# A change to a kernel

A Trainium2 kernel in raw Bass. Each change is traced through the code before it is run; then its result is given, and at the end why.

## The inputs

From the reference program:

~~~python
D_MODEL = 1024
BATCH = 1
SEQ = 1024
DEPTH = 1
DEC_BATCH = 8
DEC_SEQ = 16
PAST_LEN = 128
CHUNK = 64
Q_BLOCK = 128
HEAD_DIM = 64
SB_HEADS = 8
FOX_HEADS = 8
SB_WIDTH = SB_HEADS * HEAD_DIM
FOX_WIDTH = FOX_HEADS * HEAD_DIM
IN_WIDTH = 3 * SB_WIDTH + 3 * FOX_WIDTH + FOX_HEADS
N_GROUPS = 4
EXPERTS_PER_GROUP = 4
N_EXPERTS = N_GROUPS * EXPERTS_PER_GROUP
TOP_K = 2
EXPERT_HIDDEN = 256
N_MOD = 6
RMS_EPS = 1e-6
kernel_name = 'stickbreak_fox_hmoe_stream_step'
_drawn_inputs = setup_inputs
def setup_inputs(seed: int = 0) -> dict:
    key = jax.random.key(seed)
    ks = jax.random.split(key, 32)
    f32 = jnp.float32
    def nrm(k, shape, scale):
        return jax.random.normal(k, shape, f32) * scale
    d = D_MODEL
    return {
        'x_prompt': nrm(ks[0], (BATCH, SEQ, d), 1.0),
        'x_sample': nrm(ks[1], (DEC_BATCH, DEC_SEQ, d), 1.0),
        'cache_sb_k': nrm(ks[2], (DEPTH, DEC_BATCH, SB_HEADS, PAST_LEN, HEAD_DIM), 1.0),
        'cache_sb_v': nrm(ks[3], (DEPTH, DEC_BATCH, SB_HEADS, PAST_LEN, HEAD_DIM), 1.0),
        'cache_fox_k': nrm(ks[4], (DEPTH, DEC_BATCH, FOX_HEADS, PAST_LEN, HEAD_DIM), 1.0),
        'cache_fox_v': nrm(ks[5], (DEPTH, DEC_BATCH, FOX_HEADS, PAST_LEN, HEAD_DIM), 1.0),
        'cache_fox_logf': jax.nn.log_sigmoid(2.0 + nrm(ks[6], (DEPTH, DEC_BATCH, FOX_HEADS, PAST_LEN), 1.0)),
        'c_prompt': nrm(ks[7], (BATCH, d), 1.0),
        'c_sample': nrm(ks[8], (DEC_BATCH, d), 1.0),
        'w_ada': nrm(ks[9], (DEPTH, d, N_MOD * d), d ** -0.5),
        'b_ada': nrm(ks[10], (DEPTH, N_MOD * d), 0.01),
        'g_mix': 1.0 + nrm(ks[11], (DEPTH, d), 0.02),
        'w_in': nrm(ks[12], (DEPTH, d, IN_WIDTH), d ** -0.5),
        'b_f': 2.0 + nrm(ks[13], (DEPTH, FOX_HEADS), 0.1),
        'w_ba': nrm(ks[14], (DEPTH, SB_WIDTH, d), SB_WIDTH ** -0.5),
        'w_bb': nrm(ks[15], (DEPTH, FOX_WIDTH, d), FOX_WIDTH ** -0.5),
        'w_gate': nrm(ks[16], (DEPTH, d, 2 * d), d ** -0.5),
        'b_gate': nrm(ks[17], (DEPTH, 2 * d), 0.01),
        'w_out': nrm(ks[18], (DEPTH, d, d), d ** -0.5),
        'g_moe': 1.0 + nrm(ks[19], (DEPTH, d), 0.02),
        'w_rg': nrm(ks[20], (DEPTH, d, N_GROUPS), d ** -0.5),
        'b_rg': nrm(ks[21], (DEPTH, N_GROUPS), 0.01),
        'w_re': nrm(ks[22], (DEPTH, d, N_EXPERTS), d ** -0.5),
        'b_re': nrm(ks[23], (DEPTH, N_EXPERTS), 0.01),
        'w1': nrm(ks[24], (DEPTH, N_EXPERTS, d, EXPERT_HIDDEN), d ** -0.5),
        'w3': nrm(ks[25], (DEPTH, N_EXPERTS, d, EXPERT_HIDDEN), d ** -0.5),
        'w2': nrm(ks[26], (DEPTH, N_EXPERTS, EXPERT_HIDDEN, d), EXPERT_HIDDEN ** -0.5),
        'g_final': 1.0 + nrm(ks[27], (d,), 0.02),
    }
def setup_inputs(seed=0):
    import zlib
    import numpy as np
    out = dict(_drawn_inputs(seed))
    spreads = {}
    factors = {'b_gate': 22.662,
     'b_rg': 55.438,
     'b_re': 60.634,
     'g_final': 30.141,
     'g_mix': 2.779,
     'cache_fox_logf': 2.843,
     'g_moe': 3.749}
    for name, (base, spread) in spreads.items():
        noise = np.random.default_rng([zlib.crc32(name.encode()), seed]).standard_normal(out[name].shape)
        drawn = base * np.exp(spread * noise) if base else spread * noise
        out[name] = __import__('jax').numpy.asarray(drawn.astype(out[name].dtype))
    for name, factor in factors.items():
        out[name] = (out[name] * factor).astype(out[name].dtype)
    return out
~~~

## The kernel

This version passes the check below. Parts that the changes do not touch are left out, as marked.

~~~python
import concourse.bass as bass
from concourse import mybir
from contextlib import ExitStack
F32 = mybir.dt.float32
F32R = mybir.dt.float32r
BF16 = mybir.dt.bfloat16
I32 = mybir.dt.int32
ACT = mybir.ActivationFunctionType
ALU = mybir.AluOpType
AX = mybir.AxisListType.X
P = 128
D = 1024
KD = D // P
SEQ = 1024
NB, NQ, PAST = 8, 16, 128
T = SEQ + NB * NQ
TT = T // P
# ... lines 18 to 21 left out
PASTS = NB * PAST
SB_Q, SB_K, SB_V = 0, 512, 1024
FX_Q, FX_K, FX_V, FX_F = 1536, 2048, 2560, 3072
# ... lines 25 to 31 stand in the diff
    def __init__(self, sem, base=0):
        self.sem, self.base, self.n = sem, base, 0
    def inc(self, ins):
# ... lines 35 to 41 left out
def program(nc, x_prompt, x_sample, cache_sb_k, cache_sb_v, cache_fox_k, cache_fox_v, cache_fox_logf,
            c_prompt, c_sample, w_ada, b_ada, g_mix, w_in, b_f, w_ba, w_bb, w_gate, b_gate, w_out,
            g_moe, w_rg, b_rg, w_re, b_re, w1, w3, w2, g_final,
            y_prompt, y_sample, sbk_p, sbv_p, fxk_p, fxv_p, lf_p, sbk_s, sbv_s, fxk_s, fxv_s, lf_s):
    scratch = lambda name, shape, dt=F32: nc.dram_tensor(name, shape, dt, kind="Internal").ap()
    ada_d = scratch("ada_d", (6, NB + 1, D))
# ... lines 48 to 53 left out
    x1_d = scratch("x1_d", (T, D))
    h2_d = scratch("h2_d", (T, D))
    moe_d = scratch("moe_d", (T + P, D))
# ... lines 57 to 62 left out
        def sem(name):
            taken.append(nc.alloc_semaphore(f"{stage}_{name}"))
            return taken[-1]
        if stage != "all":
            ctx.callback(give_back)
        sb = lambda name, shape, dt=F32: ctx.enter_context(nc.sbuf_tensor(f"{stage}_{name}", shape, dt))
        return sb, sem
    with top:
        sb, sem = holder(top, "all")
        ident = sb("ident", [P, P])
# ... lines 73 to 77 left out
        G = top.enter_context(nc.psum_tensor("G", [P, 6, 512], F32))
        TB = top.enter_context(nc.psum_tensor("TB", [P, 2, 512], F32))
        def stage_pre(hhi, hlo, wvhi, wvlo, z):
            ctx = ExitStack()
            with ctx:
# ... lines 83 to 172 left out
                def _(pool):
# ... lines 174 to 176 left out
                    step.then_wait(pool, pool.affine_select(out=ident[:], in_=ident[:], compare_op=ALU.not_equal, fill=1.0, base=0,
# ... lines 178 to 181 left out
                def _(pe):
# ... lines 183 to 188 left out
                    pe.transpose(G[:, 5, 0:NV], vrow[:, :], ident[0:NV, 0:NV]).then_inc(vec_turned, 1)
# ... lines 190 to 202 left out
                    def turn_ada(n):
                        pe.wait_ge(ada_row, n + 1)
                        pe.transpose(TB[:, n % 2, P:2 * P], ada[n % 2][:], ident[:]).then_inc(ada_turned, 1)
# ... lines 206 to 383 left out
        def stage_project(hhi, hlo, wvhi, wvlo, z, first_q, first_in, last_gate, last_out, rows, cached, h_plain):
            ctx = ExitStack()
            with ctx:
                sb, sem = holder(ctx, "proj")
                right = lambda name, shape, dt=F32: ctx.enter_context(nc.sbuf_tensor(f"proj_{name}", shape, dt, side="right"))
                KH, TH = KD // 2, T // 2
                HC = TH // 2
                RAWS, RING, AHEAD = 3, 4, 3
                def block_of(name, **side):
                    with nc.sbuf_tensor(f"proj_{name}", [P, 2, KH, TH], F32, **side) as plain:
# ... lines 394 to 431 left out
                STEPS = [(p, m) for p in range(NP) for m in range(7)]
                NS = len(STEPS)
                part = lambda b, j, t: b[:, j * KH:(j + 1) * KH, t * TH:(t + 1) * TH]
# ... lines 435 to 449 left out
                def ready_before(s, i, half):
                    adds = copies = 0
                    first = s - STEPS[s][1]
# ... lines 453 to 461 left out
                SIGMOIDS = [(0, 1, 4), (1, 0, 5), (1, 1, 6), (0, 0, 7)]
# ... lines 463 to 469 left out
                def row(p, i):
                    return last_gate[:] if p == NP - 1 and i == 0 else rows[:, 2 * (p % 2) + i, :]
# ... lines 472 to 679 left out
                def _(act):
# ... lines 681 to 722 left out
                    def sigmoid(p, n):
                        i, half, step = SIGMOIDS[n]
# ... lines 725 to 759 left out
                def _(dve):
# ... lines 761 to 783 left out
                    def forget():
# ... lines 785 to 791 left out
                        for b in range(NB):
                            lo, new = SEQ + b * PAST, SEQ + PASTS + b * NQ
# ... lines 794 to 799 left out
                    def low_wide(c):
                        dve.wait_ge(wide_hi, c + 1)
                        flat = lambda b: b[:, 2 * c:2 * c + 2, :].rearrange("p k n -> p (k n)")
# ... lines 803 to 867 left out
        def stage_items(yhi, ylo, first_q, first_in, last_out, early, ada_raw):
            ctx = ExitStack()
            with ctx:
# ... lines 871 to 875 left out
                ks = [first_q[:, 1, :], sb("ks1", [P, T])[:]]
# ... lines 877 to 900 left out
                A_UNITS = [(r, half) for r in (2, 3, 4) for half in both]
# ... lines 902 to 974 left out
                def _(sp):
# ... lines 976 to 980 left out
                    def load_past(pr):
                        f, u, j = pr // PAIRS, pr % PAIRS, pr % 2
                        sp.dma_start(kc[j][:], kc_d[pr]).then_inc(kc_in[j], 16)
                        new = qk_d[8 * f + u, :, SEQ:T].rearrange("p (b i) -> p b i", i=NQ)
# ... lines 985 to 996 left out
                    def load_f(pr):
                        u, j = pr % PAIRS, pr % 2
                        for e in both:
                            h, row = 2 * u + e, fb[j][:, e, :]
# ... lines 1001 to 1013 left out
                    def load_a(n):
                        r, half = A_UNITS[n]
# ... lines 1016 to 1018 left out
                    def store_a(n):
                        r, half = A_UNITS[n]
                        sp.wait_ge(a_ready, n + 1)
                        for j in range(4):
                            col = half * 512 + j * P
# ... lines 1024 to 1070 left out
                def _(pe):
# ... lines 1072 to 1130 left out
                    def values(n):
# ... lines 1132 to 1157 left out
                        else:
                            for e in both:
                                pe.matmul(G[side_of[e], 4 + y % 2, 0:P], vt[j][:, TT - 1, side_of[e]], w[:, 2 + e, :], start=True, stop=False)
                            for b in range(NB):
                                new = slice(b * NQ, (b + 1) * NQ)
# ... lines 1163 to 1245 left out
                def _(dve):
# ... lines 1247 to 1297 left out
                    def modulate(n):
                        r, half = A_UNITS[n]
                        rows = slice(0, 3 * LO + NR)
                        row = a_row(n)[rows]
# ... lines 1302 to 1326 left out
        def stage_merge(yhi, ylo, mhi, mlo, oraw, early, q_place, owhi, owlo):
            ctx = ExitStack()
            with ctx:
# ... lines 1330 to 1336 left out
                sg = [q_place[:, j, :] for j in range(3)] + [sb("sg3", [P, T])[:]]
# ... lines 1338 to 1349 left out
                def _(sp):
# ... lines 1351 to 1354 left out
                    def load_gate(n):
                        if n >= 4:
                            sp.wait_ge(mix_lo, n // 2 - 1)
                        sp.dma_start(sg[n % 4][:], gate_d[n % 2 * KD + n // 2]).then_inc(sg_in[n % 4], 16)
# ... lines 1359 to 1395 left out
                def _(act):
                    def high(n):
# ... lines 1398 to 1400 left out
                        act.activation(whi[n % 4], wraw[n % 4], ACT.Copy).then_inc(w_hi, 1)
                    def split_out(chunks):
                        for c in chunks:
                            act.activation(owhi[:, 2 * c:2 * c + 2, 0:512], oraw[c][:], ACT.Copy).then_inc(o_hi, 1)
                    def high_mix(i):
                        act.wait_ge(mix_ready, i + 1)
                        act.activation(mhi[:, i, :], sg[2 * i % 4][:], ACT.Copy).then_inc(mix_hi, 1)
# ... lines 1408 to 1415 left out
                    for c in range(NC):
# ... lines 1417 to 1421 left out
                        act.activation(third(mhi[:, KD - 1], c), third(sg[(NU - 2) % 4], c), ACT.Copy).then_inc(third_hi, 1)
                    split_out(range(1, SPLIT))
                @block.vector
                def _(dve):
# ... lines 1426 to 1430 left out
                    def gate(n):
# ... lines 1432 to 1434 left out
                        dve.tensor_tensor(wide(sg[n % 4]), G[:, g:g + 3, 0:CH], wide(sg[n % 4]), ALU.mult).then_inc(m_ready, 1)
                    def low_mix(i):
                        dve.wait_ge(mix_hi, i + 1)
                        dve.tensor_tensor(mlo[:, i, :], sg[2 * i % 4][:], mhi[:, i, :].bitcast(F32), ALU.subtract).then_inc(mix_lo, 1)
# ... lines 1439 to 1446 left out
                    a, b = sg[(NU - 2) % 4], sg[(NU - 1) % 4]
# ... lines 1448 to 1463 left out
        class Values:
            def __init__(self, eng, table, top, first=None):
                self.eng, self.table, self.top, self.first, self.seen = eng, table, top, first, {}
            def __getitem__(self, n):
                if n == 0 and self.first is not None:
                    return self.first
                if n not in self.seen:
                    self.seen[n] = self.eng.value_load(self.table[0:1, n:n + 1], min_val=0, max_val=self.top)
# ... lines 1472 to 1481 stand in the diff
                    sp.dma_start(self.g2[1][i * NQ:(i + 1) * NQ, :], ada_d[5, i + 1:i + 2, :].to_broadcast([NQ, D])).then_inc(self.g2_in, 16)
                elif i == NB:
# ... lines 1484 to 1516 stand in the diff
        def stage_tail(mhi, mlo, gate_w, gate_b, gate_row, raw, tile_expert, tile_side, token, dest, share, whi, wlo, staged, first):
            ctx = ExitStack()
            with ctx:
# ... lines 1520 to 1530 left out
                x1 = [sb(f"x1{j}", [P, D]) for j in range(3)]
# ... lines 1532 to 1584 left out
                wv = w_out[0].rearrange("(k p) n -> p k n", p=P)
                NCH, SPLIT, LOW_SPLIT = 8, 2, 1
                NR = NB + 1
                rows_of = {r: (mod[:, r - 2, :], raw[r - 2][:].rearrange("p k n -> p (k n)")) for r in (2, 3, 4)}
                def chunk(b, c):
                    return b[:, 2 * (c % 4):2 * (c % 4) + 2, c // 4 * 512:(c // 4 + 1) * 512]
                def raw_chunk(c):
# ... lines 1592 to 1598 stand in the diff
                    return G[LO * j:LO * j + NR, 2, 0:256]
                @block.sync
                def _(sp):
                    def load_w(c):
                        sp.dma_start(raw_chunk(c), chunk(wv, c)).then_inc(w_in_[c % 4], 16)
                    def load_x(t):
# ... lines 1605 to 1607 left out
                        sp.dma_start(x1[t % 3][:], src).then_inc(x_in[t % 3], 16)
                    def load_mod(r, s):
# ... lines 1610 to 1612 left out
                        else:
                            if r - 2 >= LOW_SPLIT:
                                sp.wait_ge(w_lo, r - 1 - LOW_SPLIT)
                            for b in range(NB):
# ... lines 1617 to 1636 left out
                    for t in range(TT):
# ... lines 1638 to 1640 left out
                        sp.dma_start(x1_d[t * P:(t + 1) * P, :], x1[t % 3][:]).then_inc(x1_out[t % 3], 16)
# ... lines 1642 to 1653 left out
                    expert, side = Values(sp, tile_expert, NE - 1), Values(sp, tile_side, 1, 0)
# ... lines 1655 to 1662 left out
                def _(pool):
# ... lines 1664 to 1687 left out
                    part = Count(w_step)
                    pool.wait_ge(weights_known, 2)
                    part.then_wait(pool, pool.tensor_copy(wp[:, 0, :], flat_w))
                    part.then_wait(pool, pool.tensor_tensor(w_rest[:, 0, :], flat_w, wp[:, 0, :], ALU.subtract))
                    part.then_wait(pool, pool.tensor_copy(wp[:, 1, :], w_rest[:, 0, :]))
                    part.then_wait(pool, pool.tensor_tensor(w_rest[:, 1, :], w_rest[:, 0, :], wp[:, 1, :], ALU.subtract))
# ... lines 1694 to 1700 left out
                def _(pe):
                    def out(t, halves=(0, 1)):
                        for half in halves:
                            if t >= 2:
                                pe.wait_ge(gated, t - 1)
                            for k in range(KD):
                                if t < 2 and k % 2 == 0 and 4 * half + k // 2 >= LOW_SPLIT:
                                    pe.wait_ge(w_lo, 4 * half + k // 2 + 1 - LOW_SPLIT)
# ... lines 1709 to 1737 left out
                    def logit(t):
# ... lines 1739 to 1741 left out
                        pe.matmul(TB[:, 0, t * 32:t * 32 + NG + NE], strips[t % 2][:], pick[:, 0:NG + NE], start=True, stop=True).then_inc(logits, 1)
# ... lines 1743 to 1782 left out
                    pe.matmul(TB[:, 1, 256:256 + TT * NE], ones[:], M[:].rearrange("p t e -> p e t"), start=True, stop=True).then_inc(prefix, 1)
# ... lines 1784 to 1796 left out
                def _(act):
                    def high(c):
                        if c >= 4:
                            act.wait_ge(w_in_[c % 4], 16)
                        act.activation(chunk(whi, c), raw_chunk(c), ACT.Copy).then_inc(w_hi, 1)
                    def root(t):
                        act.wait_ge(x1_ready, t + 1)
                        act.activation(h2[t % 2][:], x1[t % 3][:], ACT.Square, accum_out=ss[:, t:t + 1]).then_inc(squared, 1)
                        act.wait_ge(squared, t + 1)
                        act.activation(ss[:, t:t + 1], ss[:, t:t + 1], ACT.Sqrt, bias=eps[:, 0:1], scale=1.0 / D).then_inc(rooted, 1)
                    def last_root():
# ... lines 1808 to 1813 left out
                        act.activation(h2[t % 2][:, 512:D], x1[t % 3][:, 512:D], ACT.Square, accum_out=ss[:, t:t + 1]).then_inc(squared, 1)
# ... lines 1815 to 1817 left out
                    def take(t):
# ... lines 1819 to 1821 left out
                        act.activation(h2T[t % 2][:], G[:, 4:6, :].rearrange("p c (k n) -> p (c k) n", n=P), ACT.Copy).then_inc(h2T_ready, 1)
                    def take_strip(t):
# ... lines 1824 to 1826 left out
                        act.activation(strips[t % 2][:], TB[:, 1, t % 2 * P:(t % 2 + 1) * P], ACT.Copy).then_inc(strip_taken, 1)
# ... lines 1828 to 1845 left out
                    for j in range(4):
                        act.activation(gate_row[LO * j:LO * j + NR, 0:256], gate_strip(j), ACT.Copy).then_inc(gate_taken, 1)
                    act.wait_ge(consts, 13)
                    act.wait_ge(tile_onehot, 1)
                    act.activation(to[:, :, 2, :], to[:, :, 0, :], ACT.Copy, scale=row_id[:, 0:1]).then_inc(row_onehot, 1)
                    for i in range(4):
                        if i % 2 == 0:
                            act.wait_ge(first.u_in[0][i // 2], 32)
                        act.activation(first_quarter(first.uhi, i), first_raw(i), ACT.Copy).then_inc(first.u_hi, 1)
                @block.vector
                def _(dve):
# ... lines 1857 to 1873 left out
                    def last_residual():
                        t = TT - 1
                        h, x = h2[t % 2], x1[t % 3]
                        dve.wait_ge(mod_in[2, 1], 16 * NB)
# ... lines 1878 to 1886 left out
                    def last_norm():
                        t = TT - 1
                        dve.wait_ge(mod_in[4, 1], 16 * NB)
                        dve.wait_ge(mod_in[3, 1], 16 * NB)
# ... lines 1891 to 1903 left out
                    def norm(t):
# ... lines 1905 to 1909 left out
                        dve.scalar_tensor_tensor(h2[t % 2][:], x1[t % 3][:], ss[:, t:t + 1], rows_of[4][0], ALU.mult, ALU.mult).then_inc(scaled, 1)
                    dve.tensor_reduce(pick[:], ident[:].rearrange("p (j n) -> p n j", n=LO), AX, ALU.add).then_inc(pick_ready, 1)
# ... lines 1912 to 1947 left out
                    flat = lambda X: X[:].rearrange("p t g j -> p t (g j)")
                    dve.tensor_tensor(M[:], flat(X1), flat(X2), ALU.add).then_inc(m_ready, 1)
# ... lines 1950 to 1978 left out
                    do(dve.tensor_tensor(DD[:], TB[:, 1, 0:TT * NE].rearrange("p (t e) -> p t e", e=NE), total[:].rearrange("p e t -> p t e"), ALU.add))
                    do(dve.scalar_tensor_tensor(DD[:], cnt[:].unsqueeze(1).to_broadcast([P, TT, NE]), float(P), DD[:], ALU.mult, ALU.add))
                    for c, X in enumerate((X1, X2)):
                        do(dve.tensor_tensor(flat(X), flat(X), DD[:], ALU.mult))
                        do(dve.tensor_reduce(sl[:, c, :], flat(X), AX, ALU.add))
# ... lines 1984 to 2001 left out
                    col = lambda bank, c: TB[:, bank, c * SLOT_TILES:(c + 1) * SLOT_TILES]
                    step.inc(dve.tensor_copy(te[:], col(0, 2)))
                    do(dve.tensor_scalar(te2[:], col(0, 0), spare[:, 1:2], spare[:, 0:1], ALU.mult, ALU.add))
                    dve.scalar_tensor_tensor(token, col(0, 1), float(P), te[:], ALU.mult, ALU.add).then_inc(token_ready, 1)
                    do(dve.tensor_tensor(te2[:], te2[:], te[:], ALU.add))
                    step.inc(dve.scalar_tensor_tensor(dest, col(0, 1), float(P), te2[:], ALU.mult, ALU.add))
                    dve.wait_ge(shared, 1)
                    do(dve.tensor_copy(share, col(1, 2)))
                    do(dve.tensor_tensor(share, col(1, 1), share, ALU.add))
                    do(dve.tensor_tensor(share, col(1, 0), share, ALU.add))
                    for i in range(2):
                        dve.wait_ge(first.u_hi, i + 1)
                        dve.tensor_tensor(first_quarter(first.ulo, i), first_raw(i), first_quarter(first.uhi, i).bitcast(F32),
                                          ALU.subtract).then_inc(first.u_lo, 1)
        def stage_experts(tile_expert, tile_side, tok, dest, share, first, last):
            ctx = ExitStack()
            with ctx:
                sb, sem = holder(ctx, "experts", first.taken)
                NT = SLOT_TILES
                HK = KD // 2
                hg, u_in, d_in, raw_up, raw_down = first.hg, first.u_in, first.d_in, first.raw_up, first.raw_down
                ghi = [sb(f"ghi{j}", [P, KD, P], F32R) for j in range(2)]
                glo = [sb(f"glo{j}", [P, KD, P], F32R) for j in range(2)]
                uhi1, dhi1 = sb("uhi1", [P, KD, 2 * EH], F32R), sb("dhi1", [P, 2, D], F32R)
                sb("first_place", [P, 2, KD, 2 * EH])
                uhi = [first.uhi, uhi1]
                ulo = [first.ulo, sb("ulo1", [P, KD, 2 * EH], F32R)]
                dhi = [sb("dhi0", [P, 2, D], F32R), dhi1]
                dlo = [sb(f"dlo{j}", [P, 2, D], F32R) for j in range(2)]
# ... lines 2031 to 2037 stand in the diff
                y_out = sem("ey_out")
                u_hi, u_lo = first.u_hi, first.u_lo
                names = ("g_turned", "g_hi", "g_lo", "d_hi", "d_lo", "up_done", "sg_ready", "gated", "a_ready",
# ... lines 2041 to 2056 stand in the diff
                turned_g = G[:, 0:2, :]
                def up(n):
                    return G[:, 2 + n % 2, :]
                def summed(t):
                    return places[t % 4] if t < SUMS else by_half(x1[t])
# ... lines 2062 to 2068 stand in the diff
                    side = Values(sp, tile_side, 1, 0)
                    def other(n):
                        return experts[n] != experts[n - 1]
                    def load_up(n, c):
                        sp.wait_ge(u_lo, splits(n - 2, c))
                        first.load_up(sp, n, c, experts[n], side[n], other(n))
                    def load_down(n):
                        sp.wait_ge(d_lo, n - 1)
                        first.load_down(sp, n, experts[n], side[n], other(n))
                    def load_x1(t):
                        sp.dma_start(x1[t], x1_d[t * P:(t + 1) * P, :]).then_inc(x1_in[t], 16)
                    first.load_up(sp, 1, 0, experts[1], side[1], other(1))
                    first.load_up(sp, 1, 1, experts[1], side[1], other(1))
                    first.load_down(sp, 1, experts[1], side[1], other(1))
                    load_up(2, 0)
                    load_up(2, 1)
                    for n in range(NT + 2):
                        if 1 <= n < NT - 1:
                            load_down(n + 1)
                        if n + 3 < NT:
                            load_up(n + 3, 0)
                            load_up(n + 3, 1)
                        if n >= 16:
# ... lines 2092 to 2101 stand in the diff
                    sp.wait_ge(y_out, 16 * NT)
                    for t in range(TT):
                        sp.dma_start(y[t], moe_d[t * P:(t + 1) * P, :]).then_inc(y_in[t], 16)
                    for t in range(TT):
                        sp.wait_ge(o_ready, t + 1)
                        dst = y_prompt[0, t * P:(t + 1) * P, :] if t < TT - 1 else y_sample.rearrange("b i n -> (b i) n")
                        sp.dma_start(dst, x1[t]).then_inc(o_out, 16)
                    sp.wait_ge(o_out, 16 * TT)
                @block.gpsimd
                def _(pool):
                    def gather(n):
                        if n >= 4:
                            pool.wait_ge(g_turned, n - 3)
                        first.gather(pool, n, tok, h2_d)
                    def add_rows(n):
                        pool.wait_ge(y_act, n + 1)
# ... lines 2118 to 2124 stand in the diff
                    for n in range(NT + 2):
                        if n + 4 < NT:
                            gather(n + 4)
                        if n >= 2:
                            add_rows(n - 2)
                    pool.wait_ge(y_out, 16 * NT)
                @block.tensor
                def _(pe):
                    def turn_rows(n):
                        pe.wait_ge(hg_in[n % 4], 16 * (n // 4 + 1))
# ... lines 2135 to 2141 stand in the diff
                        pe.wait_ge(g_lo, n + 1)
                        if n >= 2:
                            pe.wait_ge(a_ready, n - 1)
                        for k in range(KD):
                            if n == 0 and k % QK == 0:
                                pe.wait_ge(u_lo, k // QK + 1)
                            elif k % HK == 0:
                                pe.wait_ge(u_lo, splits(n, k // HK))
                            for q, (a, w) in enumerate(((ghi, uhi), (ghi, ulo), (glo, uhi))):
                                m = pe.matmul(up(n), a[j][:, k, :], w[j][:, k, :], start=k == 0 and q == 0, stop=k == KD - 1 and q == 2)
                        m.then_inc(up_done, 1)
                    def turn_act(n):
                        pe.wait_ge(a_ready, n + 1)
# ... lines 2155 to 2161 stand in the diff
                        pe.wait_ge(a_lo, n + 1)
                        pe.wait_ge(d_lo, n + 1)
                        if n:
                            pe.wait_ge(y_act, n)
                            pe.wait_ge(y_dve, n)
                        for c in range(2):
                            for k in range(2):
                                for q, (a, w) in enumerate(((ahi, dhi), (ahi, dlo), (alo, dhi))):
# ... lines 2170 to 2172 left out
                    def place_x1(t):
                        if t == 0:
                            pe.wait_ge(g_lo, NT)
                        elif t == 1:
                            pe.wait_ge(a_ready, NT)
                        elif t == 2:
                            pe.wait_ge(y_act, NT)
                            pe.wait_ge(y_dve, NT)
                        elif t == 3:
                            pe.wait_ge(a_lo, NT)
# ... lines 2183 to 2188 stand in the diff
                        pe.wait_ge(weighed, t + 1)
                        for c in range(2):
                            m = pe.matmul(places[t % 4][:, c, :], ident[:], by_half(y[t])[:, c, :], start=False, stop=True)
                        m.then_inc(x2_pe, 1)
                    turn_rows(0)
                    for n in range(NT + 1):
                        if n < NT:
                            mm_up(n)
                        if n + 1 < NT:
# ... lines 2198 to 2200 left out
                        if n < NT:
# ... lines 2202 to 2209 left out
                def _(act):
                    def high_up(n, c):
                        j = n % 2
                        if n >= 2:
# ... lines 2214 to 2220 stand in the diff
                            act.wait_ge(up_done, n - 1)
                        act.activation(ghi[n % 2][:].rearrange("p (c k) n -> p c (k n)", c=2), turned_g, ACT.Copy).then_inc(g_hi, 1)
                    def gate(n):
# ... lines 2224 to 2226 left out
                        act.activation(sg[n % 2][:], up(n)[:, 0:EH], ACT.Sigmoid).then_inc(sg_ready, 1)
                    def high_down(n):
# ... lines 2229 to 2231 left out
                        act.activation(dhi[n % 2][:], raw_down(side[n]), ACT.Copy).then_inc(d_hi, 1)
                    def high_act(n):
                        act.wait_ge(a_turned, n + 1)
                        if n >= 2:
                            act.wait_ge(down_done, 2 * (n - 1))
# ... lines 2237 to 2245 stand in the diff
                        if 1 <= n <= NT:
                            high_act(n - 1)
                        if n >= 2:
                            take(n - 2)
                        if n + 1 < NT:
                            high_up(n + 1, 0)
                        if n < NT:
                            gate(n)
                        if n + 1 < NT:
                            high_rows(n + 1)
                            high_up(n + 1, 1)
                        if n < NT:
                            high_down(n)
                    act.wait_ge(up_done, NT)
                    for t in range(TT):
# ... lines 2261 to 2264 left out
                        act.activation(by_half(sqd), summed(t), ACT.Square, accum_out=ss[:, t:t + 1]).then_inc(squared, 1)
                        act.wait_ge(squared, t + 1)
                        act.activation(ss[:, t:t + 1], ss[:, t:t + 1], ACT.Sqrt, bias=eps[:, 0:1], scale=1.0 / D).then_inc(rooted, 1)
                @block.vector
                def _(dve):
                    def low_up(n, c):
# ... lines 2271 to 2277 stand in the diff
                        dve.tensor_tensor(glo[n % 2][:].rearrange("p (c k) n -> p c (k n)", c=2), turned_g,
                                          ghi[n % 2][:].bitcast(F32).rearrange("p (c k) n -> p c (k n)", c=2), ALU.subtract).then_inc(g_lo, 1)
                    def gate(n):
                        s = sg[n % 2]
                        dve.wait_ge(sg_ready, n + 1)
                        dve.tensor_tensor(s[:], up(n)[:, 0:EH], s[:], ALU.mult).then_inc(gated, 1)
                        dve.wait_ge(gated, n + 1)
                        dve.scalar_tensor_tensor(s[:], up(n)[:, EH:2 * EH], share[:, n:n + 1], s[:], ALU.mult, ALU.mult).then_inc(a_ready, 1)
# ... lines 2286 to 2289 left out
                    def low_act(n):
                        j = n % 2
                        dve.wait_ge(a_hi, n + 1)
                        dve.tensor_tensor(alo[j][:].rearrange("p k n -> p (k n)"), TB[:, j, 0:EH],
# ... lines 2294 to 2302 stand in the diff
                    for n in range(NT + 2):
                        if 1 <= n <= NT:
                            low_act(n - 1)
                        if n >= 2:
                            take(n - 2)
                        if 1 <= n <= NT:
                            low_down(n - 1)
                        if n + 1 < NT:
                            low_up(n + 1, 0)
                        if n < NT:
                            gate(n)
                        if n + 1 < NT:
                            low_rows(n + 1)
                            low_up(n + 1, 1)
                    def total(t):
                        if t == 0:
                            dve.wait_ge(last.g2_in, 16 * (1 + NB))
                        dve.wait_ge(y_in[t], 16)
                        dve.tensor_tensor(y[t], y[t], g2[t // (TT - 1)][:], ALU.mult).then_inc(weighed, 1)
                        if t >= SUMS:
                            dve.wait_ge(x1_in[t], 16)
                            dve.wait_ge(weighed, t + 1)
                            dve.tensor_tensor(x1[t], x1[t], y[t], ALU.add).then_inc(x2_dve, 1)
                    def norm(t):
                        if t == 0:
                            dve.wait_ge(last.gf_in, 16)
                        dve.wait_ge(rooted, t + 1)
# ... lines 2330 to 2336 stand in the diff
                        if t >= LAG:
                            norm(t - LAG)
        mixed = ExitStack()
# ... lines 2340 to 2342 left out
        with nc.sbuf_tensor("last_gate", [P, T], F32, side="right") as last_gate, nc.sbuf_tensor("rows", [P, 4, T], F32, side="right") as rows, \
                nc.sbuf_tensor("cached", [P, 2, PASTS], F32, side="right") as cached:
            pass
        with nc.sbuf_tensor("y_place", [P, 2, KD, T], F32R, side="right"), nc.sbuf_tensor("first_q", [P, 3, T], F32, side="right") as first_q, \
# ... lines 2347 to 2357 left out
        token, dest = (slots[:, j * SLOT_TILES:(j + 1) * SLOT_TILES].bitcast(I32) for j in range(2))
        share = slots[:, 2 * SLOT_TILES:3 * SLOT_TILES]
        with nc.sbuf_tensor("yhi", [P, KD, T], F32R, side="right") as yhi, nc.sbuf_tensor("ylo", [P, KD, T], F32R, side="right") as ylo, \
                nc.sbuf_tensor("q_place", [P, 3, T], F32, side="right") as q_place, \
# ... lines 2362 to 2367 left out
            with nc.sbuf_tensor("spent", [P, (KD + 2) * D], F32) as spent:
                gate_w, gate_b, gate_row = spent[:, 0:KD * D].rearrange("p (k n) -> p k n", n=D), spent[0:1, KD * D:(KD + 1) * D], spent[:, (KD + 1) * D:]
                with nc.sbuf_tensor("first_uhi", [P, KD, 2 * EH], F32R) as first_uhi, nc.sbuf_tensor("first_ulo", [P, KD, 2 * EH], F32R) as first_ulo:
# ... lines 2371 to 2374 left out
        with nc.sbuf_tensor("plain", [P, 2, KD, D], F32, side="right") as plain:
            first = First(plain, first_uhi, first_ulo)
            with mixed:
                stage_tail(mhi, mlo, gate_w, gate_b, gate_row, oraw, tile_expert, tile_side, token, dest, share, whi, wlo, plain[:, 1], first)
            last = Last()
# ... lines 2380 to 2400 left out
~~~

## The check

Each version is built for the chip and then run in the instruction-level simulator with its race detector on. The run must end, and the outputs must be finite and agree with the reference within bounds. A version can fail by a data race, a semaphore race, a deadlock, NaN or inf, wrong values, a read of memory that it has not written, or a refusal by the build. The simulator fills memory that was never written with NaN and refuses most reads of bytes that still belong to an earlier tile.

## Change 1, to the kernel above

~~~diff
--- before.py
+++ after.py
@@ -25,7 +25,7 @@
 NG, EG, NE, EH = 4, 4, 16, 256
 SLOT_TILES = 33
 MASKED = -1.0e30
-EARLY = 1
+YO = 3
 LO = 32
 EPS = 1e-6
 class Count:
@@ -1472,10 +1472,8 @@
                 return self.seen[n]
         class Last:
             def __init__(self):
-                self.x1 = [sb(f"x1_{j}", [P, D]) for j in range(EARLY)]
                 self.g2 = [sb(f"g2_{j}", [P, D]) for j in range(2)]
                 self.gf = sb("gf", [P, D])
-                self.x1_in = [sem(f"last_x1_in{j}") for j in range(EARLY)]
                 self.g2_in, self.gf_in = sem("last_g2_in"), sem("last_gf_in")
             def load(self, sp, i):
                 if i < NB:
@@ -1484,33 +1482,30 @@
                     sp.dma_start(self.g2[0][:], ada_d[5, 0:1, :].to_broadcast([P, D])).then_inc(self.g2_in, 16)
                 elif i == NB + 1:
                     sp.dma_start(self.gf[:], g_final.rearrange("(a n) -> a n", a=1).to_broadcast([P, D])).then_inc(self.gf_in, 16)
-                elif i < NB + 2 + EARLY:
-                    t = i - NB - 2
-                    sp.dma_start(self.x1[t][:], x1_d[t * P:(t + 1) * P, :]).then_inc(self.x1_in[t], 16)
         class First:
             def __init__(self, plain, uhi, ulo):
                 self.uhi, self.ulo = uhi, ulo
                 flat = plain[:].rearrange("p a k n -> p (a k n)")
-                self.ur = flat[:, 0:2 * KD * 2 * EH].rearrange("p (s k n) -> p s k n", s=2, n=2 * EH)
+                self.ur = flat[:, 0:2 * KD * 2 * EH].rearrange("p (s w k n) -> p s w k n", s=2, w=2, n=EH)
                 self.dr = flat[:, 8 * D:12 * D].rearrange("p (s k n) -> p s k n", s=2, n=D)
                 self.hg = [flat[:, (12 + j) * D:(13 + j) * D] for j in range(4)]
                 self.row = lambda r: flat[:, r * D:(r + 1) * D]
                 self.taken = [nc.alloc_semaphore(f"first_{n}") for n in ("u00", "u01", "u10", "u11", "d0", "d1", "g0", "g1", "g2", "g3", "u_hi", "u_lo")]
                 self.u_in, self.d_in, self.hg_in = (self.taken[0:2], self.taken[2:4]), self.taken[4:6], self.taken[6:10]
                 self.u_hi, self.u_lo = self.taken[10:12]
-                self.w1v, self.w3v = (w[0].rearrange("e (k p) n -> p e k n", p=P) for w in (w1, w3))
-                self.w2v = w2[0].rearrange("e (k p) n -> p e k n", p=P)
+                self.w1v, self.w3v = (w[0].rearrange("e (p k) n -> p e k n", p=P) for w in (w1, w3))
+                self.w2v = w2[0].rearrange("e (p k) n -> p e k n", p=P)
             def gather(self, pool, n, tok, h2_d):
                 pool.indirect_dma_start(self.hg[n % 4], None, h2_d, bass.IndirectOffsetOnAxis(ap=tok[:, n:n + 1], axis=0)).then_inc(self.hg_in[n % 4], 16)
             def raw_up(self, side, c):
-                return self.ur[:, bass.ds(side, 1), c * (KD // 2):(c + 1) * (KD // 2), :].rearrange("p a k n -> p (a k) n")
+                return self.ur[:, bass.ds(side, 1), :, c * (KD // 2):(c + 1) * (KD // 2), :].rearrange("p a w k n -> p a k w n")[:, 0]
             def raw_down(self, side):
                 return self.dr[:, bass.ds(side, 1)].rearrange("p a k n -> p (a k) n")
             def load_up(self, sp, n, c, expert, side, new):
                 ks = slice(c * (KD // 2), (c + 1) * (KD // 2))
-                for col, wv in ((0, self.w1v), (EH, self.w3v)):
-                    sp.dma_start(self.ur[:, bass.ds(side, 1), ks, col:col + EH].rearrange("p a k n -> p (a k) n"),
-                                 wv[:, bass.ds(expert, 1), ks].rearrange("p a k n -> p (a k) n"), cond=new).then_inc(self.u_in[n % 2][c], 16)
+                for w, wv in enumerate((self.w1v, self.w3v)):
+                    sp.dma_start(self.ur[:, bass.ds(side, 1), w, ks].rearrange("p a k n -> p (a k n)"),
+                                 wv[:, bass.ds(expert, 1), ks].rearrange("p a k n -> p (a k n)"), cond=new).then_inc(self.u_in[n % 2][c], 16)
             def load_down(self, sp, n, expert, side, new):
                 sp.dma_start(self.raw_down(side), self.w2v[:, bass.ds(expert, 1)].rearrange("p a k n -> p (a k) n"), cond=new)\
                   .then_inc(self.d_in[n % 2], 16)
@@ -1592,7 +1587,7 @@
                     return raw[c][:] if c < 4 else chunk(staged, c)
                 def first_quarter(b, i):
                     ks = slice(i * (KD // 4), (i + 1) * (KD // 4))
-                    return b[:, ks, :]
+                    return b[:, ks, :].rearrange("p k (w n) -> p k w n", w=2)
                 def first_raw(i):
                     return first.raw_up(0, i // 2)[:, i % 2 * (KD // 4):(i % 2 + 1) * (KD // 4)]
                 def gate_strip(j):
@@ -2031,7 +2026,7 @@
                 sg = [sb(f"esg{j}", [P, EH]) for j in range(2)]
                 ahi = [sb(f"ahi{j}", [P, 2, P], F32R) for j in range(2)]
                 alo = [sb(f"alo{j}", [P, 2, P], F32R) for j in range(2)]
-                yo = [sb(f"yo{j}", [P, D]) for j in range(2)]
+                yo = [sb(f"yo{j}", [P, D]) for j in range(YO)]
                 hg_in = first.hg_in
                 QK = KD // 4
                 splits = lambda n, c: 2 * n + c + 1 + (2 if n else c + 1)
@@ -2041,16 +2036,16 @@
                          "a_turned", "a_hi", "a_lo", "down_done", "y_act", "y_dve")
                 (g_turned, g_hi, g_lo, d_hi, d_lo, up_done, sg_ready, gated, a_ready,
                  a_turned, a_hi, a_lo, down_done, y_act, y_dve) = [sem("e_" + n) for n in names]
-                spare_rows = [first.row(r) for r in range(16)] + [yo[(NT - 1) % 2][:]]
-                x1 = [b[:] for b in last.x1] + [first.row(r) for r in (13, 14, 15, 12, 0, 1, 2, 3)]
+                spare_rows = [first.row(r) for r in range(16)] + [yo[(NT - 1) % YO][:]]
+                x1 = [first.row(r) for r in (13, 14, 15, 12, 0, 1, 2, 3)] + [yo[(NT - 3) % YO][:]]
                 y = spare_rows[4:12] + spare_rows[16:]
                 SUMS = 7
                 places = [G[:, 0:2, :], G[:, 2:4, :], G[:, 4:6, :], TB[:, 0:2, :]]
                 by_half = lambda b: b.rearrange("p (c n) -> p c n", c=2)
-                sqd, g2, gf = yo[(NT - 2) % 2][:], last.g2, last.gf
+                sqd, g2, gf = yo[(NT - 2) % YO][:], last.g2, last.gf
                 ss = sb("ss", [P, TT])
                 y_in = [sem(f"y_in{t}") for t in range(TT)]
-                x1_in = last.x1_in + [sem(f"x1_in{t}") for t in range(EARLY, TT)]
+                x1_in = [sem(f"x1_in{t}") for t in range(TT)]
                 weighed, x2_pe, x2_dve, squared, rooted, inverted, o_ready, o_out = (
                     sem("weighed"), sem("x2_pe"), sem("x2_dve"), sem("squared"), sem("rooted"), sem("inverted"), sem("o_ready"), sem("o_out"))
                 block = ctx.enter_context(nc.Block())
@@ -2062,7 +2057,7 @@
                 def pieces(n):
                     return [slice(0, QK), slice(QK, HK)] if n == 0 else [slice(0, HK)]
                 def half(b, c):
-                    return b[:, c * HK:(c + 1) * HK, :]
+                    return b[:, c * HK:(c + 1) * HK, :].rearrange("p k (w n) -> p k w n", w=2)
                 @block.sync
                 def _(sp):
                     experts = Values(sp, tile_expert, NE - 1)
@@ -2092,10 +2087,12 @@
                             last.load(sp, n - 16)
                         if NT - 4 <= n < NT:
                             sp.wait_ge(g_turned, n + 1)
-                            load_x1(EARLY + n - (NT - 4))
+                            load_x1(n - (NT - 4))
                     sp.wait_ge(u_lo, splits(NT - 1, 1))
-                    for t in range(EARLY + 4, TT):
+                    for t in range(4, TT - 1):
                         load_x1(t)
+                    sp.wait_ge(y_out, 16 * (NT - 2))
+                    load_x1(TT - 1)
                     sp.wait_ge(d_lo, NT)
                     sp.wait_ge(g_turned, NT)
                     sp.wait_ge(up_done, NT)
@@ -2118,7 +2115,7 @@
                         pool.wait_ge(y_dve, n + 1)
                         if n:
                             pool.wait_ge(y_out, 16 * n)
-                        pool.indirect_dma_start(moe_d, bass.IndirectOffsetOnAxis(ap=dest[:, n:n + 1], axis=0), yo[n % 2][:], None,
+                        pool.indirect_dma_start(moe_d, bass.IndirectOffsetOnAxis(ap=dest[:, n:n + 1], axis=0), yo[n % YO][:], None,
                                                 compute_op=ALU.add).then_inc(y_out, 16)
                     for n in range(1, 4):
                         gather(n)
@@ -2135,7 +2132,7 @@
                         if n:
                             pe.wait_ge(g_lo, n)
                         for k in range(KD):
-                            m = pe.transpose(G[:, k // 4, (k % 4) * P:(k % 4 + 1) * P], hg[n % 4][:, k * P:(k + 1) * P], ident[:])
+                            m = pe.transpose(G[:, k // 4, (k % 4) * P:(k % 4 + 1) * P], hg[n % 4][:, k::KD], ident[:])
                         m.then_inc(g_turned, 1)
                     def mm_up(n):
                         j = n % 2
@@ -2155,7 +2152,7 @@
                         if n >= 2:
                             pe.wait_ge(a_lo, n - 1)
                         for k in range(2):
-                            m = pe.transpose(TB[:, n % 2, k * P:(k + 1) * P], sg[n % 2][:, k * P:(k + 1) * P], ident[:])
+                            m = pe.transpose(TB[:, n % 2, k * P:(k + 1) * P], sg[n % 2][:, k::2], ident[:])
                         m.then_inc(a_turned, 1)
                     def mm_down(n):
                         j = n % 2
@@ -2183,6 +2180,9 @@
                         else:
                             pe.wait_ge(o_ready, t - 3)
                         pe.wait_ge(x1_in[t], 16)
+                        for _ in range(4 if t == 2 else 0):
+                            for c in range(2):
+                                pe.matmul(places[t % 4][:, c, :], ident[:], by_half(x1[t])[:, c, :], start=True, stop=True)
                         for c in range(2):
                             pe.matmul(places[t % 4][:, c, :], ident[:], by_half(x1[t])[:, c, :], start=True, stop=False)
                     def add_y(t):
@@ -2214,7 +2214,7 @@
                             act.wait_ge(up_done, n - 1)
                         act.wait_ge(u_in[j][c], 32 * (n // 2 + 1))
                         for part in pieces(n):
-                            act.activation(half(uhi[j], c)[:, part, :], raw_up(side[n], c)[:, part, :], ACT.Copy).then_inc(u_hi, 1)
+                            act.activation(half(uhi[j], c)[:, part], raw_up(side[n], c)[:, part], ACT.Copy).then_inc(u_hi, 1)
                     def high_rows(n):
                         act.wait_ge(g_turned, n + 1)
                         if n >= 2:
@@ -2237,9 +2237,9 @@
                         act.activation(ahi[n % 2][:].rearrange("p k n -> p (k n)"), TB[:, n % 2, 0:EH], ACT.Copy).then_inc(a_hi, 1)
                     def take(n):
                         act.wait_ge(down_done, 2 * n + 1)
-                        if n >= 2:
-                            act.wait_ge(y_out, 16 * (n - 1))
-                        act.activation(yo[n % 2][:, 0:512], G[:, 4, :], ACT.Copy).then_inc(y_act, 1)
+                        if n >= YO:
+                            act.wait_ge(y_out, 16 * (n - YO + 1))
+                        act.activation(yo[n % YO][:, 0:512], G[:, 4, :], ACT.Copy).then_inc(y_act, 1)
                     side = Values(act, tile_side, 1, 0)
                     high_rows(0)
                     for n in range(NT + 2):
@@ -2271,7 +2271,7 @@
                         j = n % 2
                         for i, part in enumerate(pieces(n)):
                             dve.wait_ge(u_hi, splits(n, c) - len(pieces(n)) + i + 1)
-                            dve.tensor_tensor(half(ulo[j], c)[:, part, :], raw_up(side[n], c)[:, part, :], half(uhi[j], c)[:, part, :].bitcast(F32),
+                            dve.tensor_tensor(half(ulo[j], c)[:, part], raw_up(side[n], c)[:, part], half(uhi[j], c)[:, part].bitcast(F32),
                                               ALU.subtract).then_inc(u_lo, 1)
                     def low_rows(n):
                         dve.wait_ge(g_hi, n + 1)
@@ -2294,9 +2294,9 @@
                                           ahi[j][:].bitcast(F32).rearrange("p k n -> p (k n)"), ALU.subtract).then_inc(a_lo, 1)
                     def take(n):
                         dve.wait_ge(down_done, 2 * n + 2)
-                        if n >= 2:
-                            dve.wait_ge(y_out, 16 * (n - 1))
-                        dve.tensor_copy(yo[n % 2][:, 512:1024], G[:, 5, :]).then_inc(y_dve, 1)
+                        if n >= YO:
+                            dve.wait_ge(y_out, 16 * (n - YO + 1))
+                        dve.tensor_copy(yo[n % YO][:, 512:1024], G[:, 5, :]).then_inc(y_dve, 1)
                     side = Values(dve, tile_side, 1, 0)
                     low_up(0, 1)
                     low_rows(0)
@@ -2330,7 +2330,7 @@
                         dve.reciprocal(ss[:, t:t + 1], ss[:, t:t + 1]).then_inc(inverted, 1)
                         dve.wait_ge(inverted, t + 1)
                         dve.scalar_tensor_tensor(by_half(x1[t]), summed(t), ss[:, t:t + 1], by_half(gf[:]), ALU.mult, ALU.mult).then_inc(o_ready, 1)
-                    LAG = 2
+                    LAG = 3
                     for t in range(TT + LAG):
                         if t < TT:
                             total(t)
~~~

### Trace

1. Hunks in order.
 - `EARLY = 1` becomes `YO = 3`.
 - `Last` loses `x1_0` ([P, D], 4096 bytes per partition), its semaphore and its load.
 - `First`: `ur` becomes (s w k n); the w1, w3, w2 views become `(p k)`; `raw_up` is 4-D; `load_up` writes one w plane per DMA.
 - `first_quarter` and `half` gain a w dim.
 - `yo` has three slots; `x1`, `y[8]` and `sqd` are re-mapped; `x1_in` is all local.
 - The `load_x1` indices move, and a `y_out` wait is added on sync.
 - The scatter and both `take`s use `n % YO`.
 - The transposes read `k::KD` and `k::2`.
 - Eight extra matmuls go into `places[2]`.
 - `LAG` goes from 2 to 3.

2. Do the permuted contractions still pair up? For up, the weight row on partition p, chunk k is 8p+k. `hg[n % 4][:, k::KD]` has column p at 8p+k, so they match. For down, the w2 row is 2p+k, and `sg[n % 2][:, k::2]` picks 2p+k. Both sums run over the same pairs.

3. Raw layout. `ur` holds 2·2·8·256 = 8192 elements, rows 0 to 7 as before. Side 0 is rows 0-3. For c=0, w=1, the DMA writes offset 2048 plus k 0-3, 1024 elements contiguous on both sides, since the source k step is 256. `raw_up` yields p,k,w,n with steps 256, 2048, 1. `half` yields the same shape over [k][512], so w=0 fills columns 0-255 and w=1 fills 256-511, as `up(n)[:, 0:EH]` expects. There are three free dims per operand, within three 3-D patterns for `tensor_tensor`. Each load still gives 32 per half.

4. Slots of `yo`. `take(3)` writes yo[0] after `y_out` >= 16, tile 0's scatter. `take(32)` writes yo[2] after 16·30, which covers tile 29. The pool waits 16·n before scatter n, so only one scatter is in flight and a partial count cannot pass a threshold early. This closes.

5. Tail aliases. x1[0] is row 13 = hg[1], loaded at n=29 after `g_turned` >= 30; no tile 33 reuses it. Rows 14, 15 and 12 follow with 31, 32 and 33. x1[4..7] are rows 0-3, loaded after the last `u_lo`. x1[8] is yo[30 % 3 = 0]; its load follows `y_out` >= 496, and scatter 31 cannot start before that value, so tile 30's read is finished. y[8] is yo[2], read back after 16·33. `sqd` is yo[1]. The three are distinct.

6. Could the new sync wait or `LAG = 3` lock? All expert loads are issued before the `y_out` wait. PE's `place_x1(4)` needs `o_ready` 1, which is norm(0), run after total(3). total(3) needs only `y_in[3]`. norm(0) needs the root of tile 0, whose sum precedes it. PE's loop order is left out, but no total waits on PE, so the larger lag makes no cycle.

7. Extra matmuls. They come after `y_act` and `y_dve` at NT and after `x1_in[2]`, on banks 4 and 5. The following matmul has `start=True` and clears the bits, so the value is right.

8. What did the removed `x1_0` hold in place? Space looks neutral: 4096 bytes out, 4096 in for yo2. The positions are not neutral. `first.uhi` and `first.ulo` are handles made earlier, inside `with nc.sbuf_tensor("spent", [P, (KD + 2) * D], F32)`, and are still used through the expert stage. Their bytes are kept free only by `sb("first_place", [P, 2, KD, 2 * EH])`, an otherwise unused allocation of 32768 bytes.
 Below it, the stage allocates ghi 8192, glo 8192, uhi1 16384 and dhi1 8192, together 40960. `spent` is 10·1024·4 = 40960. So `first_place` sits over the two tensors only if the base under ghi equals the base under `spent`.

9. The base under ghi includes `Last`, built by the top-level `sb` after `mixed` is released. Before: x1_0 4096 + g2 8192 + gf 4096 = 16384. `oraw`, used as four [P, 2, 512] chunks, is also 4·4096 = 16384, and spent plus first_uhi plus first_ulo is 73728, the size of mhi plus mlo. The allocations of `oraw`, mhi and mlo are left out, so their order is inferred. The passing version supports it: `dhi1` lies directly below the hole and `ulo1` directly above, both live with the first tensors, so the hole had to be exact.
 After: `Last` is 12288. No printed line makes up the 4096 bytes, since yo2 is allocated after `first_place`. From the old base b, first_uhi and first_ulo hold b+57344 to b+90112. `first_place` now holds b+53248 to b+86016.

10. Who takes the exposed 4096 bytes? The next allocation is `sb("ulo1", ...)` at b+86016 for 16384. Its first 4096 bytes are its k=0,1 (2048 bytes each). On the other side they are `first.ulo` k=6,7. The two tensors share memory.

11. First trip. DVE runs `low_up(0, 1)`, `low_rows(0)`, then at n=0 `low_up(1, 0)`, which writes ulo1 k 0-3. Its printed wait is on `u_hi`, from ACT's `high_up(1, 0)`, which follows loading of tile 1 and has its PE wait only under `if n >= 2`. PE's `mm_up(0)` reads ulo[0] at k=6,7 after `u_lo`. Nothing printed makes DVE wait for `up_done` before writing ulo1; the two buffers were meant to be separate. So DVE's write and PE's read of the same bytes are unordered.
 Later trips repeat it: tile 2's low half in k=6,7 against tile 3's in k=0,1. Values would also suffer whenever the write lands first, but small low parts might stay inside the bounds.

12. Weighing. The layout, slot, tail and lag changes close. The shift of `first_place` by 4096 bytes puts ulo1 over the end of first_ulo, and the detector would meet it in the first expert tile as an unordered SBUF write and read. Wrong values rank second. The doubt rests on the unseen allocation lines and on stack-like placement. The forecast is a data race.

Verdict before the run: it fails with a data race (chance of passing: 17 in 100).

### Result

The version read memory that it had not written, or went out of bounds.

~~~text
RuntimeError: Attempt to read data for sbuf tensor first_ulo (id: 104) accessed memory that's potentially conflicting with
  - experts_ulo1 (line 68, 
~~~

## Trying a fix

Steps 8 to 10 found this: the message, cut after `line 68,`, names `first_ulo` against `experts_ulo1`, the predicted pair. `Last` must again take 16384 bytes below `first_place`; allocating the third `yo` slot there supplies the missing 4096 without adding space.

~~~diff
--- before.py
+++ after.py
@@ -1473,4 +1473,5 @@
         class Last:
             def __init__(self):
+                self.yo = sb(f"yo_{YO - 1}", [P, D])
                 self.g2 = [sb(f"g2_{j}", [P, D]) for j in range(2)]
                 self.gf = sb("gf", [P, D])
@@ -2027,5 +2028,5 @@
                 ahi = [sb(f"ahi{j}", [P, 2, P], F32R) for j in range(2)]
                 alo = [sb(f"alo{j}", [P, 2, P], F32R) for j in range(2)]
-                yo = [sb(f"yo{j}", [P, D]) for j in range(YO)]
+                yo = [sb(f"yo{j}", [P, D]) for j in range(YO - 1)] + [last.yo]
                 hg_in = first.hg_in
                 QK = KD // 4
~~~

`Last` returns to 4096 + 8192 + 4096 = 16384 bytes, so `first_place` should cover `first_uhi` and `first_ulo` exactly, with `ulo1` above both. The stage total is unchanged, and all three `yo` slots keep their indices. The remaining risk is a second fault, hidden until now, in the tail aliases, the accumulation order or the left-out waits. The printed counts for these agree, which favours a pass. Chance of passing: 88 in 100.

The patched version passed the check.

The pass confirms that returning 4096 bytes to `Last` cures the fault, and that no second fault the check can see lay behind it. The patched version was not run on a chip. All three `yo` slots stay, so the change gives up nothing; one slot merely moves into `Last`. The try's "must" is too strict: by the same sums, any 4096 bytes allocated beneath `first_place` would restore its base. The order of the left-out allocations stays an inference, and no run tested the other hunks alone.

## Why change 1 failed

The message shows the deciding rule: most reads of one tensor are refused where the bytes belong to another tensor. Before the change only the exact sum beneath `first_place` kept the early handles' bytes free. A chip could be harmed: two live buffers share SBUF bytes, and no printed wait holds DVE's write back until PE has read tile 0's chunks. The size of the error was not run.

The trace in hindsight. Steps 8 to 10 reached the cause, and their numbers recount correctly.

The wrong step is 12: "the detector would meet it in the first expert tile as an unordered SBUF write and read". It assumed, without weighing the alternative, that an overlap of two allocations reaches the checker as a race. Two differently named tensors shared bytes, so ownership was the more direct objection, and the check's own text lists a refusal of that kind, for bytes that still belong to an earlier tile. The missing order found in step 11 is real in the code, but the run did not report it.

Step 12 also ranked wrong values second and left the ownership refusal out altogether. Step 11's remark that small low parts might stay inside the bounds was not run.

The trace named no separate second fault, and the pass of the patched version agrees. The unordered access came from the same overlap, which the patched version removes.

To carry over. When a change adds, removes, moves or resizes a buffer allocated below a placeholder that reserves another handle's bytes, add up everything beneath the placeholder before and after. If two differently named tensors then overlap while both are still in use, and one is read where its bytes by then belong to the other, weigh a refusal of the read by ownership beside a data race: this checker refuses most such reads, and here it did so though the accesses were also unordered.
